# A change to a kernel

A Trainium2 kernel in Tile. Each change is traced through the code before it is run; then its result is given, and at the end why.

## The inputs

From the reference program:

~~~python
D_MODEL = 1024
BATCH = 1
SEQ = 512
DEPTH = 1
CHUNK = 64
D_MIX = D_MODEL
GROUP_W = D_MIX // 4
EPS = 1e-6
SB_HEADS = 4
SB_HEAD_DIM = GROUP_W // SB_HEADS
SB_BLOCK = 128
RG_WIDTH = GROUP_W
RG_BLOCKS = 4
RG_BLOCK_DIM = RG_WIDTH // RG_BLOCKS
RG_CONV = 4
RG_C = 8.0
HG_HEADS = 4
HG_DK = GROUP_W // HG_HEADS
HG_DV = GROUP_W // HG_HEADS
M2_HEADS = 4
M2_HEAD_DIM = GROUP_W // M2_HEADS
M2_GROUPS = 2
M2_STATE = 128
M2_CONV = 4
M2_CONV_DIM = GROUP_W + 2 * M2_GROUPS * M2_STATE
N_EXPERTS = 32
TOP_K = 4
D_FF = D_MODEL
SWIGLU_LIMIT = 7.0
SWIGLU_ALPHA = 1.702
MOE_BLOCK = 128
IN_WIDTHS = ([GROUP_W] * 3
             + [GROUP_W] * 2
             + [GROUP_W] * 4
             + [GROUP_W, M2_CONV_DIM, M2_HEADS])
D_IN = sum(IN_WIDTHS)
kernel_name = "hybrid_sb_rglru_hgrn2_ssd_moe"
_first_inputs = setup_inputs
_narrow_inputs = setup_inputs
~~~

The reference program's inputs, by name, type and shape:

~~~text
x: float32 [1, 512, 1024]
norm_mix_g: float32 [1, 1024]
w_in: float32 [1, 1024, 3332]
sb_norm_g: float32 [1, 256]
rg_conv_w: float32 [1, 4, 256]
rg_conv_b: float32 [1, 256]
rg_wa: float32 [1, 4, 64, 64]
rg_ba: float32 [1, 256]
rg_wx: float32 [1, 4, 64, 64]
rg_bx: float32 [1, 256]
rg_lambda: float32 [1, 256]
rg_norm_g: float32 [1, 256]
hg_lower_bounds: float32 [1, 256]
hg_norm_g: float32 [1, 256]
m2_conv_w: float32 [1, 4, 768]
m2_conv_b: float32 [1, 768]
m2_dt_bias: float32 [1, 4]
m2_a_log: float32 [1, 4]
m2_d: float32 [1, 4]
m2_norm_g: float32 [1, 256]
w_out: float32 [1, 1024, 1024]
norm_ffn_g: float32 [1, 1024]
router_w: float32 [1, 1024, 32]
router_b: float32 [1, 32]
moe_w_gu: float32 [1, 32, 1024, 2048]
moe_b_gu: float32 [1, 32, 2048]
moe_w_down: float32 [1, 32, 1024, 1024]
moe_b_down: float32 [1, 32, 1024]
final_norm_g: float32 [1024]
~~~

## The kernel

This version passes the check below. Parts that the changes do not touch are left out, as marked.

~~~python
import concourse.bass as bass
import concourse.tile as tile
from concourse import mybir
from concourse.bass import ds
from concourse.masks import make_identity
from concourse._compat import with_exitstack
from contextlib import ExitStack
from itertools import islice
import concourse._compat as _compat
def _quiet(msg, *args, **kwargs):
    pass
_compat.warn_once_per_call_stack = _quiet
# ... lines 13 to 17 left out
FR = mybir.dt.float32r
BF = mybir.dt.bfloat16
I32 = mybir.dt.int32
U32 = mybir.dt.uint32
AF = mybir.ActivationFunctionType
OP = mybir.AluOpType
PSUM = bass.MemoryType.PSUM
# ... lines 25 to 31 stand in the diff
       ("m2_conv_b", 6), ("m2_norm_g", 2), ("norm_ffn_g", 8)]
NE, NHV = 32, 13
LIMIT, ALPHA = 7.0, 1.702
RING = 8
NTB = 64
BIG, LL = 7, (0, 8, 15)
GA = [4] + [3] * 6 + [2] + [3] * 8
def moe_consts(tc, a, keep, ra, ident, gcol, bgu, bd):
# ... lines 40 to 58 left out
    nc.vector.tensor_tensor(pc[:, 4:5], pc[:, 4:5], pc[:, 3:4], op=OP.subtract)
    krow = c["krow"] = keep.tile([128, 32], F32, name="krow")
    nc.vector.tensor_scalar(krow, iota[:, 0:32], 0.0, -131072.0, op0=OP.is_equal, op1=OP.mult)
    nc.vector.tensor_tensor(krow, krow, iota[:, 0:32], op=OP.subtract)
# ... lines 63 to 69 left out
    nc.gpsimd.affine_select(tris, of, pattern=[[1, 128]], compare_op=OP.is_gt, fill=0.0, base=0, channel_multiplier=-1)
# ... lines 71 to 83 left out
def moe_biases(tc, a, bp, st):
# ... lines 85 to 87 left out
    bd = bp.tile([96, D], FR, tag="yS", name="bd")
# ... lines 89 to 95 left out
    for f in range(2):
# ... lines 97 to 99 left out
        g.tensor_tensor(b, b, bgu[:, cols], op=OP.subtract)
# ... lines 101 to 121 left out
class Router:
# ... lines 123 to 154 left out
    def bank(r):
        return r.mp.tile([128, 512], F32, name="m")
    def rstd_a(r, o, i_, scale):
        r.nc.scalar.activation(o, i_, AF.Ln, bias=r.eps, scale=scale)
        r.nc.scalar.activation(o, o, AF.Exp, scale=-0.5)
    def rstd_b(r, o, i_, scale, tmp):
        nc = r.nc
        nc.vector.tensor_scalar(i_, i_, scale, EPS, op0=OP.mult, op1=OP.add)
# ... lines 163 to 184 left out
        nc.scalar.activation(xh, h, AF.Square, accum_out=r.ssq[:, i:i + 1])
# ... lines 186 to 238 left out
    def tables(r):
# ... lines 240 to 251 left out
        sc = r.sc = rt.tile([96, 8], F32, name="sc")
# ... lines 253 to 258 left out
        PM = r.PM = rt.tile([96, NTB], F32, name="PM")
# ... lines 260 to 272 left out
    def more(r):
        nc, c, rt = r.nc, r.c, r.tb
        pc, iota, pk, PM, sc = c["pc"], c["iota"], r.pk, r.PM, r.sc
# ... lines 276 to 350 left out
def moe(ctx, tc, a, out, acc, c, ring, first, rt, mp, hp, s2p, bp, sp):
# ... lines 352 to 354 left out
    def bank():
# ... lines 356 to 358 left out
        def __init__(u, col, heavy, base=0):
# ... lines 360 to 411 left out
    def bias(us):
# ... lines 413 to 431 left out
    def gemm1(us, chunk, pre, k):
        W = chunk(k)
# ... lines 434 to 487 left out
    def gemm2(us, chunk, pre, f):
        W = down_tile(chunk, f)
        for u in us:
# ... lines 491 to 495 left out
            elif u.base:
                if f == 1:
                    act_t(u, 0, None)
                if f % 2:
                    for j in range(2):
                        W = down_tile(chunk, f - 1 + j)
# ... lines 502 to 528 left out
    def combine(u):
# ... lines 530 to 532 left out
        sc = pc[:, 0:1] if u.heavy else pc[:, 2:3] if u.base else pc[:, 1:2]
        nc.vector.tensor_scalar(S, p, sc, None, op0=OP.is_equal)
# ... lines 535 to 618 left out
    def loader(n):
        got = dict(enumerate(first)) if n == 0 else {}
        reg = None
        if n:
            col = seq[n][0].col
# ... lines 624 to 692 left out
    def final(after=None):
# ... lines 694 to 697 left out
        ws = []
        for j in range(0, NT, 2):
            for i in (j, j + 1):
                if after is not None:
                    after(i)
                o = wk.tile([128, D], F32, tag="av", name="fsq")
                nc.scalar.activation(o, acc[:, i, :], AF.Square, accum_out=fs[:, i:i + 1])
            v, ri, t_ = (fs[:, 4 * x + j:4 * x + j + 2] for x in range(3))
            rt.rstd_a(ri, v, 1.0 / D)
            ws.append((j, v, ri, t_))
        for j, v, ri, t_ in ws:
# ... lines 709 to 744 left out
def tile_kernel(ctx, tc, a, out):
    nc = tc.nc
    idp = ctx.enter_context(tc.tile_pool(name="idp", bufs=1))
    mp = ctx.enter_context(tc.tile_pool(name="mp", bufs=4, space=PSUM))
    mix_es = ctx.enter_context(ExitStack())
    ra_es = ctx.enter_context(ExitStack())
    mixtp = mix_es.enter_context(tc.tile_pool(name="mixtp", bufs=1))
    br_es = mix_es.enter_context(ExitStack())
    const = br_es.enter_context(tc.tile_pool(name="const", bufs=1))
    ps_es = mix_es.enter_context(ExitStack())
    ps = ps_es.enter_context(tc.tile_pool(name="ps", bufs=4, space=PSUM))
    proj_es = mix_es.enter_context(ExitStack())
    pre = ExitStack()
    prep = pre.enter_context(tc.tile_pool(name="prep", bufs=1))
    uw = proj_es.enter_context(tc.tile_pool(name="uw", bufs=1, side="right"))
    wst = proj_es.enter_context(tc.tile_pool(name="wst", bufs=3, side="right"))
    ctx.enter_context(tc.manual_schedule())
    def pbank():
        return ps.tile([128, 512], F32, name="p")
    def mbank():
        return mp.tile([128, 512], F32, name="m")
    xin = prep.tile([128, NT, D], F32, name="xin")
    for i in range(NT):
# ... lines 768 to 774 stand in the diff
            c0 = blocks[len(loaded)]
            w = wst.tile([128, KD, 260], F32, name="wnat")
            nc.sync.dma_start(w[:, :, 0:256], a["w_in"][0, :, c0:c0 + 256].rearrange("(k p) c -> p k c", p=128))
            if c0 == 512:
                nc.sync.dma_start(w[:, :, 256:260], a["w_in"][0, :, 3328:3332].rearrange("(k p) c -> p k c", p=128))
# ... lines 780 to 799 left out
        for hh in range(2):
            h = 2 * ti + hh
            nc.sync.dma_start(dcol[64 * hh:64 * hh + 64, ti:ti + 1], a["m2_d"][0:1, h:h + 1].to_broadcast([64, 1]))
    wab = const.tile([128, 4, 128], F32, name="wab")
# ... lines 804 to 807 left out
    tiny_t = const.tile([128, 1], F32, name="tiny_t")
    nc.gpsimd.memset(tiny_t, 2.0 ** -62)
    nc.gpsimd.memset(wab, 0.0)
    for ti in range(2):
        for hh in range(2):
            r = slice(64 * hh, 64 * hh + 64)
            nc.sync.dma_start(wab[r, ti, r], a["rg_wa"][0, 2 * ti + hh])
            nc.sync.dma_start(wab[r, 2 + ti, r], a["rg_wx"][0, 2 * ti + hh])
    uH = uw.tile([128, KD, T], FR, name="uH")
    uL = uw.tile([128, KD, T], FR, name="uL")
# ... lines 818 to 820 left out
    nc.scalar.preload_act_table_set("natural_log_exp_and_others")
    pk = [mbank() if k < 4 else pbank() for k in range(KD - 1)]
# ... lines 823 to 825 left out
    for i in range(NT):
        scr = prep.tile([128, D], F32, name="scr", bufs=2)
        ri = rst[:, i:i + 1]
        nc.scalar.activation(scr, xin[:, i, :], AF.Square, accum_out=ssq[:, i:i + 1])
        nc.scalar.activation(ri, ssq[:, i:i + 1], AF.Ln, bias=eps_t, scale=1.0 / D)
        nc.scalar.activation(ri, ri, AF.Exp, scale=-0.5)
        xs.append(prep.tile([128, D], F32, name="xs", bufs=4))
# ... lines 833 to 835 left out
    pg = pbank()
    nc.tensor.transpose(pg[:, :KD], prow0, ident[:KD, :KD])
    nc.vector.tensor_copy(gmix, pg[:, :KD])
    def split_w(w):
        m, n = w.shape[1:]
        wh = wst.tile([128, 1040], FR, name="wh")[:, :m * n].rearrange("p (m n) -> p m n", m=m)
        wl = wst.tile([128, 1040], FR, name="wl")[:, :m * n].rearrange("p (m n) -> p m n", m=m)
        nc.scalar.activation(wh, w, AF.Copy)
        nc.vector.tensor_tensor(wl, w, wh.bitcast(F32), op=OP.subtract)
# ... lines 845 to 847 left out
    class Item:
# ... lines 849 to 865 left out
        def mm(s, half):
            if half == 0 or s.tok is not None:
                s.p = mbank()
            for k in (range(KD) if s.tok is not None else range(4 * half, 4 * half + 4)):
                for q in range(3):
                    u_ = uL if q == 1 else uH
                    if s.tok is None:
                        nc.tensor.matmul(s.p, s.ws[q // 2][:, k, :], u_[:, k, :], start=(k == 0 and q == 0),
                                         stop=(k == KD - 1 and q == 2))
                    else:
                        i = s.tok
                        nc.tensor.matmul(s.p[:, :s.n], u_[:, k, 128 * i:128 * i + 128], s.ws[k // 4][q // 2][:, k % 4, :],
                                         start=(k == 0 and q == 0), stop=(k == KD - 1 and q == 2))
    def split_ahead():
        def room(m):
            held = sum(items[x].parts() for x in range(st_["i"], m))
            for x in range(st_["i"]):
                if items[x].tok is not None and items[x].block == items[st_["i"]].block:
                    return 3 - held - (2 if items[x].j == 0 else 0)
            return 3 - held
        while st_["split"] < min(len(items), st_["i"] + 3) and items[st_["split"]].parts() <= room(st_["split"]):
            items[st_["split"]].split()
            st_["split"] += 1
    def steps():
        while st_["i"] < len(items):
            n = st_["i"]
            s = items[n]
            s.mm(0)
# ... lines 894 to 897 left out
            if s.tok is None:
                s.mm(1)
# ... lines 900 to 903 left out
    def fill(n=1):
        for _ in range(n):
            next(filler, None)
    raw = {}
    def to_raw(name, sl, scale=None):
        def f(s):
            if name not in raw:
                raw[name] = t4(name)
            if scale is None:
                nc.scalar.activation(raw[name][:, sl, :], s.p, AF.Copy)
            else:
                nc.scalar.activation(raw[name][:, sl, :], s.p, AF.Copy, scale=scale)
        return f
    def conv_to(name, sl, xp, wname, nti, bname, j):
        def f(s):
            if name not in raw:
                raw[name] = t4(name)
            dst = raw[name][:, sl, :]
            x_ = xpads[xp][:, 0:T + 3]
            nc.scalar.activation(x_[:, 3:], s.p, AF.Copy)
            nc.scalar.activation(dst, s.p, AF.Identity, bias=col(bname, j), scale=col(wname, 3 * nti + j))
            for k in range(3):
                nc.vector.scalar_tensor_tensor(dst, x_[:, k:k + T], col(wname, k * nti + j), dst, op0=OP.mult, op1=OP.add)
        return f
    def v_dt(s):
        if "va" not in raw:
            raw["va"] = t4("va")
        nc.scalar.activation(raw["va"].rearrange("p i (b c) -> p (i b) c", b=2)[:, s.tok, :], s.p[:, 0:256], AF.Copy)
        nc.vector.tensor_tensor(dtr[:, s.tok, :], s.p[:, 256:260], dtb[:, 0, :], op=OP.add)
    def v_i(s):
        if "vi" not in raw:
            raw["vi"] = t4("vi")
        nc.scalar.activation(raw["vi"].rearrange("p i (b c) -> p (i b) c", b=2)[:, s.tok, :], s.p[:, 0:256], AF.Copy)
    def add(block, *evacs):
        for j, e in enumerate(evacs):
# ... lines 939 to 952 stand in the diff
        if k == 1:
            pk.append(pbank())
            for i in range(NT):
                xT(pk[7], i, 7)
        g = gmix[:, k:k + 1]
        nc.scalar.activation(uH[:, k, :], pk[k], AF.Copy, scale=g)
        nc.vector.scalar_tensor_tensor(uL[:, k, :], pk[k], g, uH[:, k, :].bitcast(F32), op0=OP.mult, op1=OP.subtract)
# ... lines 960 to 968 left out
    nc.gpsimd.affine_select(tri, ones, pattern=[[1, 128]], compare_op=OP.is_ge, fill=0.0, base=0,
                            channel_multiplier=-1)
    restart = const.tile([128, T], F32, name="restart")
    nc.gpsimd.memset(restart, 1.0)
    nc.gpsimd.memset(restart.rearrange("p (c j) -> p c j", j=128)[:, :, 0:1], 0.0)
# ... lines 974 to 979 left out
    def masks():
        nc.vector.tensor_tensor(xx, ii, jj, op=OP.bitwise_xor)
        for lv in (0, 1, 2, 3, 4):
            sh = prep.tile([128, 128], I32, name="sh", bufs=2)
# ... lines 984 to 989 left out
    mixp = br_es.enter_context(tc.tile_pool(name="mixp", bufs=1))
    def t4(name):
        return mixp.tile([128, 2, T], F32, tag="t4", bufs=T4, name=name)
    def t2(name):
        return mixp.tile([128, T], F32, tag="t2", bufs=4, name=name)
    dtr = mixp.tile([128, NT, 4], F32, name="dtr")
    xpads = [mixp.tile([128, T + 4], F32, name=f"xpad{i}") for i in range(2)]
    for xp in xpads:
        nc.gpsimd.memset(xp[:, 0:3], 0.0)
    fill(4)
    pps = pbank()
# ... lines 1001 to 1005 left out
    def col(name, j):
        return par[:, pcol[name] + j:pcol[name] + j + 1]
    AO = (0, 512, None, 896)
    fill(8)
    qT, kT = raw["qT"], raw["kT"]
    units = [(i, hp) for i in range(NT) for hp in range(2)]
    A = [dict(i=i, hp=hp, W=128 * (i + 1)) for i, hp in units]
    aT = []
    def a_z(u):
        i, hp, W = u["i"], u["hp"], u["W"]
        u["p"] = []
        for hh in range(2):
            b = 64 * hh
            p = pbank()
            nc.tensor.matmul(p[:, :W], qT[b:b + 64, hp, 128 * i:128 * i + 128], kT[b:b + 64, hp, :W], start=True, stop=True)
            u["p"].append(p)
    def a_evac(u):
        i, W = u["i"], u["W"]
        u["z"] = z = t4("z")
        for hh in range(2):
            nc.scalar.activation(z[:, hh, :W], u["p"][hh][:, :W], AF.Copy)
        nc.gpsimd.affine_select(z[:, :, 128 * i:W], z[:, :, 128 * i:W], pattern=[[0, 2], [-1, 128]],
                                compare_op=OP.is_gt, fill=-1e5, base=0, channel_multiplier=1)
    def a_keep(u):
        W = u["W"]
        zz = u["z"][:, :, :W]
        u["el"], u["cc"] = t4("el"), t4("cc")
        ee = u["el"][:, :, :W]
        nc.vector.scalar_tensor_tensor(ee, zz, -1.0, zz, op0=OP.mult, op1=OP.min)
        nc.scalar.activation(ee, ee, AF.Exp)
        nc.scalar.activation(ee, ee, AF.Ln, bias=1.0)
        nc.vector.tensor_scalar(u["cc"][:, :, :W], zz, 0.0, None, op0=OP.max)
    def a_scan(u):
        for hh in range(2):
            r_ = lambda t_: t_[:, hh, :u["W"]][:, ::-1]
            nc.vector.tensor_tensor_scan(r_(u["cc"]), r_(u["cc"]), r_(u["el"]), 0.0, op0=OP.add, op1=OP.add)
    def a_exp(u):
        zz = u["z"][:, :, :u["W"]]
        nc.vector.tensor_tensor(zz, zz, u["cc"][:, :, :u["W"]], op=OP.subtract)
        nc.scalar.activation(zz, zz, AF.Exp)
    def ablk(h, j, lo, n):
        return aT[4][:, 256 * h + lo:256 * h + lo + n] if j == 2 else aT[h][:, AO[j] + lo:AO[j] + lo + n]
    def a_tr(u):
        if not aT:
            aT.extend(t4(f"aT{h}").rearrange("p a b -> p (a b)") for h in range(5))
        i = u["i"]
        for hh in range(2):
            p = pbank()
            for j in range(i + 1):
                nc.tensor.transpose(p[:, 128 * j:128 * j + 128], u["z"][:, hh, 128 * j:128 * j + 128], ident)
            for j in range(i + 1):
                o = ablk(2 * u["hp"] + hh, j, 128 * (i - j), 128)
                if hh:
                    nc.vector.tensor_copy(o, p[:, 128 * j:128 * j + 128])
                else:
                    nc.scalar.activation(o, p[:, 128 * j:128 * j + 128], AF.Copy)
    def side(g, n=1):
# ... lines 1063 to 1070 stand in the diff
            sqs.append(t2("sq"))
            nc.scalar.activation(sqs[-1], o, AF.Square)
        yield
        for j, o in enumerate(os):
            if not (mats == "all" and j):
                p = bank()
                if mats == "all":
                    for q, sq in enumerate(sqs):
                        nc.tensor.matmul(p, ones, sq, start=q == 0, stop=q == len(sqs) - 1)
                else:
                    nc.tensor.matmul(p, mats, sqs[j], start=True, stop=True)
                yield
                rr = t2("rr")
                nc.scalar.activation(rr, p, AF.Ln, bias=eps_t, scale=1.0 / cnt)
                nc.scalar.activation(rr, rr, AF.Exp, scale=-0.5)
            m = t2("mm")
# ... lines 1087 to 1094 stand in the diff
    lbx = par[:, c0:c0 + 2]
    nc.vector.tensor_tensor(lb[:, 0, :], lbx, lbx, op=OP.subtract)
    nc.scalar.activation(lb[:, 0, :], lb[:, 0, :], AF.Exp)
    nc.vector.reciprocal(lb[:, 1, :], lb[:, 0, :])
    nc.vector.tensor_tensor(lb[:, 0, :], lb[:, 0, :], lb[:, 1, :], op=OP.mult)
    nc.vector.tensor_tensor(lb[:, 0, :], lb[:, 0, :], lb[:, 0, :], op=OP.subtract)
    nc.vector.tensor_scalar(lb[:, 1, :], lb[:, 0, :], -1.0, 1.0, op0=OP.mult, op1=OP.add)
# ... lines 1102 to 1104 left out
    def d_small():
        dv = dtr.rearrange("p i h -> p (i h)")
        nc.vector.scalar_tensor_tensor(de, dv, -1.0, dv, op0=OP.mult, op1=OP.min)
        nc.scalar.activation(de, de, AF.Exp)
        nA = dtb[:, 2, :]
        nc.scalar.activation(nA, dtb[:, 1, :], AF.Exp)
        yield
        nc.vector.tensor_scalar(dw_, de, 1.0, None, op0=OP.add)
        nc.scalar.activation(dl, dw_, AF.Ln)
        nc.vector.tensor_scalar(ddw, dw_, -1.0, None, op0=OP.add)
        nc.vector.tensor_scalar(dz0, ddw, 0.0, None, op0=OP.is_equal)
        nc.vector.tensor_tensor(ddw, ddw, dz0, op=OP.add)
        nc.vector.reciprocal(ddw, ddw)
        yield
        nc.vector.tensor_tensor(dl, dl, dz0, op=OP.add)
        nc.vector.tensor_tensor(dl, dl, ddw, op=OP.mult)
        nc.vector.tensor_tensor(dl, dl, de, op=OP.mult)
        nc.vector.scalar_tensor_tensor(dt, dv, 0.0, dl, op0=OP.max, op1=OP.add)
        nc.vector.scalar_tensor_tensor(da.rearrange("p (i h) -> p i h", h=4), dt.rearrange("p (i h) -> p i h", h=4), -1.0,
                                       nA[:, None, :].to_broadcast([128, NT, 4]), op0=OP.mult, op1=OP.mult)
        yield
        p = mbank()
        nc.tensor.matmul(p[:, 0:16], tri, da, start=True, stop=True)
        nc.tensor.matmul(p[:, 16:32], ones, da, start=True, stop=True)
        yield
        nc.vector.tensor_copy(cs, p[:, 0:16])
        nc.vector.tensor_copy(tot, p[:, 16:32])
        nc.vector.tensor_tensor(rem, tot, cs, op=OP.subtract)
        nc.vector.tensor_tensor(rem2[:, 0:12], rem[:, 0:12], tot[:, 4:16], op=OP.add)
        nc.vector.tensor_tensor(rem3[:, 0:8], rem2[:, 0:8], tot[:, 8:16], op=OP.add)
        yield
        p = mbank()
        nc.tensor.transpose(p[:16, 0:128], cs, ident)
        yield
        nc.vector.tensor_copy(csT, p[:16, 0:128])
        yield
    def rg_const():
        lam = raw["lam"] = mixp.tile([128, 3, 2], F32, name="lam")
        c = pcol["rg_lambda"]
        lx = par[:, c:c + 2]
        nc.vector.scalar_tensor_tensor(lam[:, 0, :], lx, -1.0, lx, op0=OP.mult, op1=OP.min)
        nc.scalar.activation(lam[:, 0, :], lam[:, 0, :], AF.Exp)
        w, dw, z0 = (mixp.tile([128, 2], F32, name=f"lw{i}") for i in range(3))
        l = lam[:, 1, :]
        nc.vector.tensor_scalar(w, lam[:, 0, :], 1.0, None, op0=OP.add)
        nc.scalar.activation(l, w, AF.Ln)
        yield
        nc.vector.tensor_scalar(dw, w, -1.0, None, op0=OP.add)
        nc.vector.tensor_scalar(z0, dw, 0.0, None, op0=OP.is_equal)
        nc.vector.tensor_tensor(l, l, z0, op=OP.add)
        nc.vector.tensor_tensor(dw, dw, z0, op=OP.add)
        nc.vector.reciprocal(dw, dw)
        nc.vector.tensor_tensor(l, l, dw, op=OP.mult)
        nc.vector.tensor_tensor(l, l, lam[:, 0, :], op=OP.mult)
        nc.vector.tensor_scalar(w, lx, 0.0, -1.0, op0=OP.min, op1=OP.mult)
        nc.vector.tensor_tensor(l, l, w, op=OP.add)
# ... lines 1161 to 1261 stand in the diff
            dd = t4("dd")
            G_ = bl(cG)
            nc.vector.tensor_tensor(bl(dd), G_, G_[:, :, m - 1:m].to_broadcast([128, T // m, 2 * m]), op=OP.subtract)
            nc.scalar.activation(ex.rearrange("p i (b j) -> p (i b) j", j=m), bl(dd)[:, :, m:], AF.Exp)
            nc.scalar.activation(ey.rearrange("p i (b j) -> p (i b) j", j=m), bl(dd)[:, :, :m], AF.Exp, scale=-1.0)
        return ex, ey
    def c_qk(lv, ex, ey):
        if lv == 0:
            ev = lambda t_: t_.rearrange("p i (b two) -> p i b two", two=2)
            nc.gpsimd.tensor_copy(ev(Q)[:, :, :, 0], ev(cq)[:, :, :, 0])
            nc.gpsimd.tensor_copy(ev(K)[:, :, :, 0], ev(ck)[:, :, :, 0])
            nc.vector.tensor_tensor(ev(Q)[:, :, :, 1], ev(cq)[:, :, :, 1], ex, op=OP.mult)
            nc.vector.tensor_tensor(ev(K)[:, :, :, 1], ev(ck)[:, :, :, 1], ey, op=OP.mult)
        else:
            m = 1 << lv
# ... lines 1277 to 1282 stand in the diff
            for hh in range(2):
                p = pbank()
                pv = p.rearrange("p (x t) -> p x t", t=128)
                b = 64 * hh
                for c2 in range(2):
                    for ti in range(2):
                        t0 = 128 * (2 * cp + c2)
                        nc.tensor.matmul(pv[:, 2 * c2 + ti, :], K[b:b + 64, ti, t0:t0 + 128], Q[b:b + 64, ti, t0:t0 + 128],
                                         start=True, stop=True)
                out_.append((sc[hh][:, cp], pv))
        return out_
    def c_post(lv, out_):
        for dst, pv in out_:
# ... lines 1296 to 1299 left out
            elif lv == 5:
                nc.scalar.activation(dst[0:32, :, 32:64], pv[0:32, :, 32:64], AF.Copy)
                nc.scalar.activation(dst[64:96, :, 96:128], pv[64:96, :, 96:128], AF.Copy)
            else:
                nc.scalar.activation(dst[0:64, :, 64:128], pv[0:64, :, 64:128], AF.Copy)
    LT = []
    LO = lambda h, j, lo, n: LT[4][:, 256 * h + lo:256 * h + lo + n] if j == 2 else LT[h][:, AO[j] + lo:AO[j] + lo + n]
    def d_decay(h):
        pr = mbank()
# ... lines 1309 to 1312 left out
        for j in range(NT):
            nc.vector.tensor_scalar(LO(h, j, 0, 128), pr[:, 128 * j:128 * j + 128], cs[:, 4 * j + h:4 * j + h + 1], 0.0,
                                    op0=OP.subtract, op1=OP.min)
        for j in range(NT):
            for i in range(j + 1, NT):
                bias = (rem, rem2, rem3)[i - j - 1]
                nc.scalar.activation(LO(h, j, 128 * (i - j), 128), pr[:, 128 * i:128 * i + 128], AF.Exp,
                                     bias=bias[:, 4 * j + h:4 * j + h + 1])
        for j in range(NT):
            nc.scalar.activation(LO(h, j, 0, 128), LO(h, j, 0, 128), AF.Exp)
            nc.gpsimd.affine_select(LO(h, j, 0, 128), LO(h, j, 0, 128), pattern=[[1, 128]], compare_op=OP.is_ge,
                                    fill=0.0, base=0, channel_multiplier=-1)
        yield
    def decays():
# ... lines 1327 to 1335 stand in the diff
    b4 = lambda t_: t_.rearrange("p i (c j) -> p (i c) j", j=128)
    for lv in range(7):
        o_ = c_mm(lv)
        if lv < 6:
            c_qk(lv + 1, *exy)
        c_post(lv, o_)
        if lv < 5:
# ... lines 1343 to 1349 stand in the diff
            ring = ctx.enter_context(tc.tile_pool(name="ring", bufs=RING, side="right"))
            s2p = ctx.enter_context(tc.tile_pool(name="s2p", bufs=6, side="right"))
            won = []
            for k in range(0, KD, 2):
                w = ring.tile([128, 2048], F32, name="wch")
                nc.sync.dma_start(w.rearrange("p (j f) -> p j f", j=2),
                                  a["w_out"][0, 128 * k:128 * k + 256, :].rearrange("(j p) f -> p j f", p=128))
                won += [w[:, 0:1024], w[:, 1024:2048]]
            for _ in range(3):
                w = ring.tile([128, 2048], F32, name="wch")
                LT.extend((w[:, 0:1024], w[:, 1024:2048]))
# ... lines 1361 to 1366 stand in the diff
            nc.vector.tensor_tensor(b4(dl_), b4(cG)[:, :, 127:128].to_broadcast([128, 8, 128]), b4(cG), op=OP.subtract)
            nc.scalar.activation(dl_, dl_, AF.Exp)
            side(sL, 4)
        if lv == 5:
            nc.vector.tensor_copy(gl, eG.rearrange("p i (c j) -> p i c j", j=128)[:, :, :, 127])
            nc.vector.tensor_tensor(dl_, dl_, ck, op=OP.mult)
            nc.vector.tensor_tensor(eG, eG, cq, op=OP.mult)
            qh = eG
            side(sL, 4)
        fill(1)
    def wo_half(n, c2, keep):
        if keep is not None:
            if c2 == 0:
                keep.append(ring.tile([128, 2048], FR, tag="wch", name="wos"))
            woH, woL = (keep[-1][:, 1024 * c2 + 512 * x:1024 * c2 + 512 * x + 512] for x in range(2))
        else:
            woH = s2p.tile([128, 512], FR, tag="s2", name="woH")
            woL = s2p.tile([128, 512], FR, tag="s2", name="woL")
        w = won[n][:, 512 * c2:512 * c2 + 512]
        nc.scalar.activation(woH, w, AF.Copy)
# ... lines 1387 to 1400 stand in the diff
                yield
            while m <= n - (lag(n) if lag else 0) or n == N - 1 and m < N:
                wo_mm(ps_[1][todo[m][1]], i0 + 1, todo[m][0], todo[m][1], *ws[m])
                m += 1
                if n == N - 1 and lag is not None:
# ... lines 1406 to 1424 stand in the diff
    def d_score(g, j):
        n = T - 128 * j
        p = mbank()
        nc.tensor.matmul(p[:, :n], xc[2 + g][:, 128 * j:128 * j + 128], xc[4 + g][:, 128 * j:], start=True, stop=True)
        return p
    def d_loop():
        pscore = d_score(0, 0)
        for i2 in range(2):
            p = mbank()
            for i in range(2):
                for ti in range(2):
                    nc.tensor.transpose(p[:, 256 * i + 128 * ti:256 * i + 128 * ti + 128],
                                        xc[ti][:, 128 * (2 * i2 + i):128 * (2 * i2 + i) + 128], ident)
# ... lines 1438 to 1441 left out
        for x, (g, j) in enumerate(gj):
            n = T - 128 * j
            if j == 0:
                po = mbank()
# ... lines 1446 to 1454 left out
            if j == NT - 1:
                if g == 0:
                    raw["y"] = t4("y")
                y = raw["y"][:, g, :]
                nc.vector.scalar_tensor_tensor(y, xc[g], dcol[:, g:g + 1], po, op0=OP.mult, op1=OP.add)
                nc.vector.tensor_tensor(y, y, zg[:, g, :], op=OP.mult)
# ... lines 1461 to 1463 left out
    oC = [pbank(), pbank()]
    for c in range(NT):
        t0 = 128 * c
        if c < NT - 1:
            pt = pbank()
# ... lines 1469 to 1471 left out
            nc.scalar.activation(kn, pt[:, 0:256], AF.Copy)
        for ti in range(2):
            for hh in range(2):
                h = 2 * ti + hh
                o = oC[ti][64 * hh:64 * hh + 64, t0:t0 + 128]
                nc.tensor.matmul(o, vi[:, c, 64 * h:64 * h + 64], sc[hh][:, c // 2, 2 * (c % 2) + ti, :],
                                 start=True, stop=c == 0)
            if c:
                for hh in range(2):
# ... lines 1481 to 1487 stand in the diff
            for ti in range(2):
                for hh in range(2):
                    h = 2 * ti + hh
                    nc.tensor.matmul(pu[64 * hh:64 * hh + 64, 64 * ti:64 * ti + 64], kn[:, 64 * h:64 * h + 64],
                                     vi[:, c, 64 * h:64 * h + 64], start=True, stop=True)
            for ti in range(2):
                if c == 0:
                    nc.vector.tensor_copy(st[:, ti, :], pu[:, 64 * ti:64 * ti + 64])
                else:
# ... lines 1497 to 1513 stand in the diff
    ps_es.close()
    br_es.close()
    hp = ctx.enter_context(tc.tile_pool(name="hp", bufs=2, space=PSUM))
    accp = ctx.enter_context(tc.tile_pool(name="accp", bufs=1, side="right"))
    tb = ctx.enter_context(tc.tile_pool(name="tb", bufs=1, side="right"))
    ra = ra_es.enter_context(tc.tile_pool(name="ra", bufs=1, side="right"))
# ... lines 1520 to 1522 left out
    side(th0, 100)
# ... lines 1524 to 1529 left out
    hh_ = [hp.tile([128, 1024], F32, name="h") for _ in range(2)]
    pb = [[h_[:, 0:512], h_[:, 512:1024]] for h_ in hh_]
    th1 = wo_steps(pb, 2, lambda n: min(LAG, 3 + 2 * ((n + 2) // 4)))
    side(th1, 2)
    residual(pa[0], 0)
    residual(pa[1], 1)
    t0, t1 = rt.tile(0), rt.tile(1)
    g0 = rt.gather0()
    for n in range(14):
        side(th1)
        if n % 2:
            side(t0)
            if n > 1:
                side(t1)
    side(t0, 100)
    side(t1, 100)
    residual(pb[0], 2)
    t2_, t3_ = rt.tile(2), None
    for x in ORD:
        if x == "w":
            side(th1)
        elif x == "a":
            side(t2_)
        elif x == "g":
            side(g0)
        elif x == "r":
            side(th1, 100)
            mix_es.close()
            sp = ctx.enter_context(tc.tile_pool(name="sp", bufs=3))
            while len(first) < RING - 1:
                first.append(moe_chunk(nc, ring, a, None, len(first)))
            h3 = hp.tile([128, 1024], F32, name="h")
            t3_ = rt.tile(3, [h3[:, 0:512], h3[:, 512:1024]])
            residual(pb[1], 3)
        else:
            side(t3_)
    while len(first) < RING:
        first.append(moe_chunk(nc, ring, a, None, len(first)))
    ra_es.close()
    moe(tc, a, out, acc, mc, ring, first, rt, mp, hp, s2p, bp, sp)
_INS = ["x", "norm_mix_g", "w_in", "sb_norm_g", "rg_conv_w", "rg_conv_b", "rg_wa", "rg_ba", "rg_wx", "rg_bx",
        "rg_lambda", "rg_norm_g", "hg_lower_bounds", "hg_norm_g", "m2_conv_w", "m2_conv_b", "m2_dt_bias", "m2_a_log",
        "m2_d", "m2_norm_g", "w_out", "norm_ffn_g", "router_w", "router_b", "moe_w_gu", "moe_b_gu", "moe_w_down",
        "moe_b_down", "final_norm_g"]
def kernel(**inputs):
    import numpy as _np
    import concourse.bacc as _bacc
    from concourse.bass_utils import run_bass_kernel_spmd as _run
# ... lines 1578 to 1588 left out
~~~

## The check

Each version is built for the chip and then run in the instruction-level simulator with its race detector on. The run must end, and the outputs must be finite and agree with the reference within bounds. A version can fail by a data race, a semaphore race, a deadlock, NaN or inf, wrong values, a read of memory that it has not written, or a refusal by the build. The simulator fills memory that was never written with NaN and refuses most reads of bytes that still belong to an earlier tile. Tile gives a tile its slot at its first write; tiles of one tag take their slots in the order in which the code first writes them, while other ready work may be reordered; a deadlock over slots is found when the kernel is built.

## Change 1, to the kernel above

~~~diff
--- before.py
+++ after.py
@@ -25,7 +25,8 @@
 T, D, KD, NT = 512, 1024, 8, 4
 EPS = 1e-6
 T4 = 17
-LAG = 8
+LAG = 5
+AH0, AH1 = 2, 2
 ORD = 'wawgwgwawgawgwarbabbabggbbgg'
 PAR = [("sb_norm_g", 2), ("rg_conv_w", 8), ("rg_conv_b", 2), ("rg_ba", 2), ("rg_bx", 2),
        ("rg_lambda", 2), ("rg_norm_g", 2), ("hg_lower_bounds", 2), ("hg_norm_g", 2), ("m2_conv_w", 24),
@@ -768,7 +769,7 @@
         nc.sync.dma_start(xin[:, i, :], a["x"][0, 128 * i:128 * (i + 1), :])
     prow0 = prep.tile([KD, 128], F32, name="prow0")
     nc.sync.dma_start(prow0, a["norm_mix_g"].rearrange("o (r p) -> (o r) p", p=128))
-    blocks = [0, 256, 512, 1536, 1280, 1792, 2048, 768, 1024, 2304, 2560, 2816, 3072]
+    blocks = [0, 256, 1536, 1280, 512, 768, 1024, 2304, 2048, 1792, 2560, 2816, 3072]
     loaded = []
     def load_block():
         if len(loaded) < len(blocks):
@@ -939,14 +940,14 @@
             items.append(Item(block, j, e, j if len(evacs) == 4 else None))
     add(0, to_raw("qT", 0, 0.125), to_raw("qT", 1, 0.125))
     add(1, to_raw("kT", 0), to_raw("kT", 1))
-    add(2, v_dt, v_dt, v_dt, v_dt)
-    add(3, to_raw("cf", 0), to_raw("cf", 1))
-    add(4, to_raw("cq", 0), to_raw("cq", 1))
-    add(5, v_i, v_i, v_i, v_i)
-    add(6, to_raw("cg", 0), to_raw("cg", 1))
-    add(7, *(conv_to("bx", j, j, "rg_conv_w", 2, "rg_conv_b", j) for j in range(2)))
-    add(8, to_raw("bg", 0), to_raw("bg", 1))
-    add(9, to_raw("zg", 0), to_raw("zg", 1))
+    add(2, to_raw("cf", 0), to_raw("cf", 1))
+    add(3, to_raw("cq", 0), to_raw("cq", 1))
+    add(4, v_dt, v_dt, v_dt, v_dt)
+    add(5, *(conv_to("bx", j, j, "rg_conv_w", 2, "rg_conv_b", j) for j in range(2)))
+    add(6, to_raw("bg", 0), to_raw("bg", 1))
+    add(7, to_raw("zg", 0), to_raw("zg", 1))
+    add(8, to_raw("cg", 0), to_raw("cg", 1))
+    add(9, v_i, v_i, v_i, v_i)
     for x in range(3):
         add(10 + x, *(conv_to(f"xc{x}", j, j, "m2_conv_w", 6, "m2_conv_b", 2 * x + j) for j in range(2)))
     for k in range(KD):
@@ -1063,8 +1064,11 @@
         for _ in range(n):
             if next(g, "end") == "end":
                 return
-    mH = mixtp.tile([128, KD, T], FR, name="mH")
-    mL = mixtp.tile([128, KD, T], FR, name="mL")
+    mHL = [[mixtp.tile([128, 4, T], FR, name=f"m{x}") for x in "HL"], None]
+    def m_(x, k):
+        return mHL[k // 4][x][:, k % 4, :]
+    def bt(name):
+        return mixtp.tile([128, 4, T], F32, tag="mcd", bufs=2, name=name)
     def norm_out(os, mats, cnt, gname, k0, gates=None, bank=mbank):
         sqs = []
         for o in os:
@@ -1087,8 +1091,8 @@
             nc.vector.scalar_tensor_tensor(m, o, col(gname, j), rr, op0=OP.mult, op1=OP.mult)
             if gates is not None:
                 nc.vector.tensor_tensor(m, m, gates[j], op=OP.mult)
-            nc.scalar.activation(mH[:, k0 + j, :], m, AF.Copy)
-            nc.vector.tensor_tensor(mL[:, k0 + j, :], m, mH[:, k0 + j, :].bitcast(F32), op=OP.subtract)
+            nc.scalar.activation(m_(0, k0 + j), m, AF.Copy)
+            nc.vector.tensor_tensor(m_(1, k0 + j), m, m_(0, k0 + j).bitcast(F32), op=OP.subtract)
             yield
     lb = const.tile([128, 2, 2], F32, name="lb")
     c0 = pcol["hg_lower_bounds"]
@@ -1161,101 +1165,13 @@
         nc.vector.tensor_scalar(lam[:, 2, :], l, 8.0, None, op0=OP.mult)
         nc.vector.tensor_scalar(lam[:, 1, :], lam[:, 2, :], -1.0, None, op0=OP.mult)
         yield
-    sD, rc = d_small(), rg_const()
-    a_z(A[0])
-    a_evac(A[0])
-    for n in range(8):
-        u = A[n]
-        if n < 7:
-            a_z(A[n + 1])
-        a_keep(u)
-        fill(2)
-        a_scan(u)
-        if n < 7:
-            a_evac(A[n + 1])
-        a_exp(u)
-        fill(1)
-        if n:
-            a_tr(A[n - 1])
-        side(sD)
-        side(rc)
-    cf, cq = raw["cf"], raw["cq"]
-    nc.scalar.activation(cf, cf, AF.Sigmoid)
-    sg = t4("sg")
-    nc.scalar.activation(sg, cq, AF.Sigmoid)
-    fill(1)
-    a_tr(A[7])
-    for j in range(2):
-        nc.vector.tensor_scalar(cf[:, j, :], cf[:, j, :], lb[:, 1, j:j + 1], lb[:, 0, j:j + 1], op0=OP.mult, op1=OP.add)
-    ck, cG = t4("ck"), t4("cG")
-    nc.gpsimd.tensor_scalar(ck, cf, -1.0, 1.0, op0=OP.mult, op1=OP.add)
-    nc.vector.tensor_tensor(cq, cq, sg, op=OP.mult)
-    fill(1)
-    nc.scalar.preload_act_table_set("natural_log_exp_and_others")
-    for j in range(2):
-        nc.scalar.activation(cf[:, j, :], cf[:, j, :], AF.Ln, bias=tiny_t)
-        nc.vector.tensor_tensor_scan(cG[:, j, :], restart, cf[:, j, :], 0.0, op0=OP.mult, op1=OP.add)
-    va = raw["va"].rearrange("p i (b c) -> p (i b) c", b=2)
-    oA = t4("oA")
-    for hp in range(2):
-        p = pbank()
-        for j in range(NT):
-            for hh in range(2):
-                h = 2 * hp + hh
-                nc.tensor.matmul(p[64 * hh:64 * hh + 64, 128 * j:], va[:, j, 64 * h:64 * h + 64],
-                                 ablk(h, j, 0, T - 128 * j), start=j == 0, stop=j == NT - 1)
-        nc.scalar.activation(oA[:, hp, :], p, AF.Copy)
-    nA = norm_out([oA[:, 0, :], oA[:, 1, :]], "all", 256, "sb_norm_g", 0)
-    cg = raw["cg"]
-    vi = raw["vi"].rearrange("p i (b c) -> p (i b) c", b=2)
-    def b_all():
-        bx, bg, lam = raw["bx"], raw["bg"], raw["lam"]
-        t1 = t4("t1")
-        nc.scalar.activation(t1, bg, AF.Square)
-        nc.vector.tensor_scalar(t1, t1, 0.044715, 1.0, op0=OP.mult, op1=OP.add)
-        nc.vector.tensor_tensor(t1, t1, bg, op=OP.mult)
-        yield
-        brr, big, bth = t4("brr"), t4("big"), t4("bth")
-        for j in range(2):
-            for x, (o, bn) in enumerate(((brr, "rg_ba"), (big, "rg_bx"))):
-                p = mbank()
-                nc.tensor.matmul(p, wab[:, 2 * x + j, :], bx[:, j, :], start=True, stop=True)
-                nc.scalar.activation(o[:, j, :], p, AF.Sigmoid, bias=col(bn, j))
-        yield
-        for j in range(2):
-            nc.scalar.activation(bth[:, j, :], brr[:, j, :], AF.Tanh, scale=lam[:, 2, j:j + 1])
-        nc.scalar.activation(t1, t1, AF.Sigmoid, scale=1.5957691216057308)
-        nc.vector.tensor_tensor(big, big, bx, op=OP.mult)
-        nc.vector.tensor_tensor(bg, bg, t1, op=OP.mult)
-        yield
-        for j in range(2):
-            nc.scalar.activation(brr[:, j, :], brr[:, j, :], AF.Exp, scale=lam[:, 1, j:j + 1])
-        mu = t4("mu")
-        nc.vector.tensor_tensor(mu, brr, brr, op=OP.mult)
-        nc.vector.scalar_tensor_tensor(bth, mu, 1.0, bth, op0=OP.add, op1=OP.mult)
-        yield
-        nc.scalar.activation(bth, bth, AF.Sqrt)
-        nc.scalar.preload_act_table_set("natural_log_exp_and_others")
-        yield
-        nc.vector.memset(bth[:, :, 0:1], 1.0)
-        nc.vector.tensor_tensor(big, big, bth, op=OP.mult)
-        for j in range(2):
-            nc.vector.tensor_tensor_scan(bth[:, j, :], brr[:, j, :], big[:, j, :], 0.0, op0=OP.mult, op1=OP.add)
-        yield
-        nc.vector.tensor_tensor(bth, bth, bg, op=OP.mult)
-        raw["hs"] = bth
-        yield
-    sc = [t4(f"sc{hh}").rearrange("p a (x t) -> p a x t", t=128) for hh in range(2)]
-    Q, K = t4("qb"), t4("kb")
-    for tt_ in (Q, K):
-        nc.gpsimd.memset(tt_, 0.0)
     def c_dec(lv):
         ex = t2("ex").rearrange("p (i b) -> p i b", i=2)
         ey = t2("ey").rearrange("p (i b) -> p i b", i=2)
         if lv == 0:
             ev = lambda t_: t_.rearrange("p i (b two) -> p i b two", two=2)
-            nc.scalar.activation(ex, ev(cf)[:, :, :, 1], AF.Exp)
-            nc.scalar.activation(ey, ev(cf)[:, :, :, 1], AF.Exp, scale=-1.0)
+            nc.scalar.activation(ex, ev(cG)[:, :, :, 1], AF.Exp)
+            nc.scalar.activation(ey, ev(cG)[:, :, :, 1], AF.Exp, scale=-1.0)
         else:
             m = 1 << lv
             bl = lambda t_: t_.rearrange("p i (b j) -> p (i b) j", j=2 * m)
@@ -1277,6 +1193,98 @@
             bl = lambda t_: t_.rearrange("p i (b j) -> p (i b) j", j=2 * m)
             nc.vector.tensor_tensor(bl(Q)[:, :, m:], bl(cq)[:, :, m:], ex.rearrange("p i (b j) -> p (i b) j", j=m), op=OP.mult)
             nc.vector.tensor_tensor(bl(K)[:, :, :m], bl(ck)[:, :, :m], ey.rearrange("p i (b j) -> p (i b) j", j=m), op=OP.mult)
+    sD, rc = d_small(), rg_const()
+    a_z(A[0])
+    a_evac(A[0])
+    for n in range(8):
+        u = A[n]
+        if n < 7:
+            a_z(A[n + 1])
+        a_keep(u)
+        fill(2)
+        a_scan(u)
+        if n < 7:
+            a_evac(A[n + 1])
+        a_exp(u)
+        fill(1)
+        if n:
+            a_tr(A[n - 1])
+        side(sD)
+        side(rc)
+        if n == 2:
+            cf, cq = raw["cf"], raw["cq"]
+            nc.scalar.activation(cf, cf, AF.Sigmoid)
+            nc.scalar.activation(cq, cq, AF.Silu)
+            nc.scalar.preload_act_table_set("natural_log_exp_and_others")
+            fill(2)
+            cG = t4("cG")
+            for j in range(2):
+                nc.vector.tensor_scalar(cf[:, j, :], cf[:, j, :], lb[:, 1, j:j + 1], lb[:, 0, j:j + 1], op0=OP.mult, op1=OP.add)
+        if n == 3:
+            nc.scalar.activation(cG, cf, AF.Ln, bias=tiny_t)
+            nc.gpsimd.tensor_scalar(cf, cf, -1.0, 1.0, op0=OP.mult, op1=OP.add)
+        if n == 4:
+            exy = c_dec(0)
+        if n == 5:
+            for j in range(2):
+                nc.vector.tensor_tensor_scan(cG[:, j, :], restart, cG[:, j, :], 0.0, op0=OP.mult, op1=OP.add)
+    ck = cf
+    fill(1)
+    a_tr(A[7])
+    Q, K = t4("qb"), t4("kb")
+    for tt_ in (Q, K):
+        nc.gpsimd.memset(tt_, 0.0)
+    c_qk(0, *exy)
+    exy = c_dec(1)
+    fill(1)
+    va = raw["va"].rearrange("p i (b c) -> p (i b) c", b=2)
+    oA = t4("oA")
+    for hp in range(2):
+        p = pbank()
+        for j in range(NT):
+            for hh in range(2):
+                h = 2 * hp + hh
+                nc.tensor.matmul(p[64 * hh:64 * hh + 64, 128 * j:], va[:, j, 64 * h:64 * h + 64],
+                                 ablk(h, j, 0, T - 128 * j), start=j == 0, stop=j == NT - 1)
+        nc.scalar.activation(oA[:, hp, :], p, AF.Copy)
+    nA = norm_out([oA[:, 0, :], oA[:, 1, :]], "all", 256, "sb_norm_g", 0)
+    cg = raw["cg"]
+    vi = raw["vi"].rearrange("p i (b c) -> p (i b) c", b=2)
+    def b_all():
+        bx, bg, lam, zg = raw["bx"], raw["bg"], raw["lam"], raw["zg"]
+        b0, b1 = bt("b0"), bt("b1")
+        brr, big, bth, mu = b0[:, 0:2, :], b0[:, 2:4, :], b1[:, 0:2, :], b1[:, 2:4, :]
+        for j in range(2):
+            for x, (o, bn) in enumerate(((brr, "rg_ba"), (big, "rg_bx"))):
+                p = mbank()
+                nc.tensor.matmul(p, wab[:, 2 * x + j, :], bx[:, j, :], start=True, stop=True)
+                nc.scalar.activation(o[:, j, :], p, AF.Sigmoid, bias=col(bn, j))
+        for j in range(2):
+            nc.scalar.activation(bth[:, j, :], brr[:, j, :], AF.Tanh, scale=lam[:, 2, j:j + 1])
+        nc.scalar.preload_act_table_set("natural_log_exp_and_others")
+        nc.gpsimd.tensor_tensor(big, big, bx, op=OP.mult)
+        yield
+        nc.scalar.activation(zg, zg, AF.Silu)
+        nc.scalar.activation(cg, cg, AF.Silu)
+        nc.scalar.activation(bg, bg, AF.Gelu_apprx_tanh)
+        nc.scalar.preload_act_table_set("natural_log_exp_and_others")
+        yield
+        for j in range(2):
+            nc.scalar.activation(brr[:, j, :], brr[:, j, :], AF.Exp, scale=lam[:, 1, j:j + 1])
+        nc.gpsimd.tensor_tensor(mu, brr, brr, op=OP.mult)
+        nc.vector.scalar_tensor_tensor(bth, mu, 1.0, bth, op0=OP.add, op1=OP.mult)
+        yield
+        nc.scalar.activation(bth, bth, AF.Sqrt)
+        nc.scalar.preload_act_table_set("natural_log_exp_and_others")
+        nc.vector.memset(bth[:, :, 0:1], 1.0)
+        nc.gpsimd.tensor_tensor(big, big, bth, op=OP.mult)
+        yield
+        for j in range(2):
+            nc.vector.tensor_tensor_scan(bth[:, j, :], brr[:, j, :], big[:, j, :], 0.0, op0=OP.mult, op1=OP.add)
+        nc.gpsimd.tensor_tensor(bth, bth, bg, op=OP.mult)
+        yield
+        yield from norm_out([bth[:, 0, :], bth[:, 1, :]], "all", 256, "rg_norm_g", 2)
+    sc = [t4(f"sc{hh}").rearrange("p a (x t) -> p a x t", t=128) for hh in range(2)]
     def c_mm(lv):
         out_ = []
         for cp in range(2):
@@ -1327,9 +1335,7 @@
         for h in range(4):
             yield from d_decay(h)
     sL = decays()
-    exy = c_dec(0)
-    c_qk(0, *exy)
-    exy = c_dec(1)
+    sB = b_all()
     side(nA)
     fill(1)
     gl = mixp.tile([128, 2, NT], F32, name="gl")
@@ -1343,7 +1349,9 @@
             exy = c_dec(lv + 2)
         fill(1)
         side(nA)
-        fill(2)
+        fill(1)
+        side(sB)
+        fill(1)
         if lv == 3:
             fill(100)
             proj_es.close()
@@ -1361,6 +1369,11 @@
             hg = ring.tile([128, 2048], F32, name="wch")
             bp = ctx.enter_context(tc.tile_pool(name="bp", bufs=1, side="right"))
         if lv == 4:
+            zg, xcs = raw["zg"], [raw[f"xc{x}"] for x in range(3)]
+            xc = [xcs[i // 2][:, i % 2, :] for i in range(6)]
+            for x in (1, 2, 0):
+                nc.scalar.activation(xcs[x], xcs[x], AF.Silu)
+            nc.scalar.preload_act_table_set("natural_log_exp_and_others")
             eG = t4("eG")
             nc.scalar.activation(eG, cG, AF.Exp)
             dl_ = t4("dd")
@@ -1387,14 +1400,14 @@
         nc.vector.tensor_tensor(woL, w, woH.bitcast(F32), op=OP.subtract)
         return woH, woL
     def wo_mm(p, i, k, c2, woH, woL):
-        for q, (mm, ww) in enumerate(((mH, woH), (mH, woL), (mL, woH))):
-            nc.tensor.matmul(p, mm[:, k, 128 * i:128 * i + 128], ww, start=(k == 0 and q == 0), stop=(k == KD - 1 and q == 2))
+        for q, (x, ww) in enumerate(((0, woH), (0, woL), (1, woH))):
+            nc.tensor.matmul(p, m_(x, k)[:, 128 * i:128 * i + 128], ww, start=(k == 0 and q == 0), stop=(k == KD - 1 and q == 2))
     def wo_steps(ps_, i0, lag=None):
         todo = [(k, c2) for k in range(KD) for c2 in range(2)]
         N = len(todo)
         ws, keep, m = [], None if lag is None else [], 0
         for n in range(N):
-            while len(ws) < min(n + 2, N):
+            while len(ws) < min(n + 1 + (AH0 if lag is None else AH1), N):
                 ws.append(wo_half(*todo[len(ws)], keep))
             wo_mm(ps_[0][todo[n][1]], i0, todo[n][0], todo[n][1], *ws[n])
             if n == N - 1 and lag is not None:
@@ -1406,19 +1419,8 @@
                     yield
             if n < N - 1 or lag is None:
                 yield
-    zg, xcs = raw["zg"], [raw[f"xc{x}"] for x in range(3)]
-    xc = [xcs[i // 2][:, i % 2, :] for i in range(6)]
-    sB = b_all()
-    for x in (1, 2, 0):
-        sg = t4("sg")
-        nc.scalar.activation(sg, xcs[x], AF.Sigmoid)
-        nc.vector.tensor_tensor(xcs[x], xcs[x], sg, op=OP.mult)
-    for g_ in (zg, cg):
-        sg = t4("sg")
-        nc.scalar.activation(sg, g_, AF.Sigmoid)
-        nc.gpsimd.tensor_tensor(g_, g_, sg, op=OP.mult)
     bgu, bd = moe_biases(tc, a, bp, hg)
-    side(sB)
+    side(sB, 100)
     st = mixp.tile([128, 2, 64], F32, name="st")
     xd = t4("xd").rearrange("p a (b h c) -> p (a b) h c", b=2, c=64)
     oD = []
@@ -1481,7 +1483,6 @@
                     b = 64 * hh
                     o = oC[ti][b:b + 64, t0:t0 + 128]
                     nc.tensor.matmul(o, st[b:b + 64, ti, :], qh[b:b + 64, ti, t0:t0 + 128], start=False, stop=True)
-        side(sB)
         side(dD)
         if c < NT - 1:
             pu = pbank()
@@ -1497,17 +1498,14 @@
                     nc.vector.scalar_tensor_tensor(st[:, ti, :], st[:, ti, :], gl[:, ti, c:c + 1],
                                                    pu[:, 64 * ti:64 * ti + 64], op0=OP.mult, op1=OP.add)
         side(dD)
-    side(sB)
     side(dD, 100)
-    side(sB, 100)
-    hs = raw["hs"]
+    mHL[1] = [mixtp.tile([128, 4, T], FR, tag="mcd", bufs=2, name=f"m{x}2") for x in "HL"]
     pa = [[mbank() for _ in range(2)] for _ in range(2)]
     th0 = wo_steps(pa, 0)
-    nB = norm_out([hs[:, 0, :], hs[:, 1, :]], "all", 256, "rg_norm_g", 2, bank=pbank)
     nC = norm_out(oC, blk64, 64, "hg_norm_g", 4, gates=[cg[:, 0, :], cg[:, 1, :]], bank=pbank)
     nD = norm_out(oD, ones, 128, "m2_norm_g", 6, bank=pbank)
     first = []
-    for g in (nB, nC, nD):
+    for g in (nC, nD):
         for _ in range(5):
             side(g)
             side(th0)
~~~

### Trace

1. The diff, in order.
   - Constants: `LAG` 8 to 5, and new `AH0, AH1 = 2, 2`.
   - `blocks` and the `add` calls: cf and cq move before v_dt, then bx, bg, zg, cg, v_i.
   - `mH`/`mL` become `mHL`, two halves. The second half shares tag "mcd" (bufs=2) with `bt` tiles.
   - `norm_out` writes `m_(x, k)`.
   - `c_dec` and `c_qk` move up. The cf, cq and cG work moves into the A loop at n = 2, 3, 4, 5. `ck = cf`, and level 0 reads `cG`.
   - `b_all` is rewritten on b0/b1, with Silu, Gelu and more gpsimd work. It now runs inside the level loop and includes its own norm.
   - xc uses Silu at lv 4. `wo_mm` indexes through `m_`, and `wo_steps` looks one further ahead.
   - The sB sides in the C loop go, and `nB` goes.

2. Block order against loads. `blocks` is now 0, 256, 1536, 1280, 512, 768, 1024, 2304, 2048, 1792, and so on. `add(2)` is cf (1536), `add(3)` cq (1280), `add(4)` v_dt (512), `add(5)` bx (768), `add(6)` bg (1024), `add(7)` zg (2304), `add(8)` cg (2048), `add(9)` v_i (1792). These are the same columns as before for each name. `if c0 == 512` still adds the dt columns to the v_dt block. Consistent.

3. How many `fill` steps does an item take? Lines 894-897 and 900-903 are left out. The visible code runs `s.mm(0)` and then, for feature items only, `s.mm(1)`. The natural reading is two steps per feature item and one per token item.
   - Test by total: 11 two-item blocks give 44 and two token blocks give 8, so 52. The old code filled 12 + 24 + 2 + 1 + 3*4 = 51 before level 3 and reached `fill(100)` there, which fits.
   - Test by one step per item: 30 items would be finished by n = 5, so all thirteen raw t4 tiles would be live beside aT and z, el, cc. That is over 17.
   - Two steps per feature item stands.

4. New step numbers: qT 1-4, kT 5-8, cf 9-12, cq 13-16, v_dt 17-20, bx 21-24, bg 25-28, zg 29-32, cg 33-36, v_i 37-40, xc 41-52. The printed fills before the A loop are `fill(4)` and `fill(8)`, so 12.

5. Name lookups. `raw["cf"], raw["cq"]` at n = 2 come after 12 + 9 = 21 steps, with both done at 17. `raw["vi"]` comes after 12 + 24 + 2 + 1 + 1 = 40, and the first v_i evacuation is step 38. `raw["cg"]` and `raw["zg"]` exist by then. No KeyError.

6. `dtr`. Its only printed writer is `v_dt`: `nc.vector.tensor_tensor(dtr[:, s.tok, :], s.p[:, 256:260], ...)`, now steps 18 to 21. Its reader is `d_small`, whose first part runs `nc.vector.scalar_tensor_tensor(de, dv, -1.0, dv, ...)` with `dv = dtr.rearrange(...)`. When is that issued?
   - `side(sD)` stands in the loop body for every n and is unchanged. At n = 0 the fills are 12 + 2 + 1 = 15.
   - In the old order v_dt was steps 9 to 12, so all four token slices were written before `side(sD)` at n = 0.
   - In the new order step 15 is inside cq, and no slice of `dtr` has been written when `de` is computed.
   - The next `side(sD)`, at n = 1, follows step 18. The `dv` read in `dt = max(dv, 0) + dl` comes at n = 2 after 21. Only the first read is early, but it covers all 16 columns.

7. Can Tile repair this? Dependencies are tracked from the order in which accesses are traced. A read traced before the write gets no edge from it; the later write waits for the read instead. `dtr` is a fresh mixp tile with no memset among the printed lines. The read therefore meets a tile that has never been written. Six more hidden fill steps would be needed before n = 0 to avoid it. Lines 1001-1005 are not printed, but the counts in step 3 leave no sign of such fills.

8. t4 slots (17). At n = 5, after `a_keep`: q, k, cf, cq, va, bx, bg, cG is 8. aT has 4, since `aT[4]` is first written by `a_tr(A[4])`. With z4, z5, el, cc that makes 16, and zg at step 31 makes 17. At n = 7: cf, cq, va, bx, bg, cG, zg, cg is 8, aT is 5, and z6, z7, el, cc give 17. The first v_i evacuation is step 38, the `fill(1)` after `a_scan(A[7])` and `a_exp(A[7])`. `a_scan(A[7])` frees el7 on VectorE, so it asks for no eighteenth.

9. t2 (4 slots): ex and ey with sq, sq, later ex, ey, rr, mm, peak at 4. The new norm in `sB` starts at lv 5, when no new ex/ey is made. Fits.

10. "mcd": b0 and b1 are last read in sB, finished by `side(sB, 100)`. `mHL[1]` is set afterwards and first written by nC. th0 reaches k = 4 at n = 8, after nC's five sides have written it. Ordered.

11. `wo_steps`: with AH0 = 2 three pairs are live, six s2p tiles of 6. th1's ring tiles peak at 5 live, with 3 slots free plus those released from `won`. Holds.

12. Level 0 reads `cG` before the scan at n = 5 overwrites it; `c_dec(0)` is at n = 4, so Tile orders the overwrite after it. `ck = cf` is written at n = 3 after the Ln reads cf. Sound.

13. Weighing: the early read of `dtr` follows from the unchanged `side(sD)` at n = 0 against v_dt at steps 17-20, and it holds on every schedule. The t4 slots at n = 7 are tight but suffice. The forecast is a read of never-written memory by `d_small`, whose NaN would otherwise spread into dt and da.

Verdict before the run: it reads memory that it has not written, or goes out of bounds (chance of passing: 13 in 100).

### Result

The version read memory that it had not written, or went out of bounds.

~~~text
RuntimeError: Attempt to read data for sbuf tensor dtr_279 (id: 55) accessed memory that's potentially conflicting with
  - xin_81 (line 767, id: 6)
~~~

## Trying a fix

Step 6 of the trace found this. The tensor `dtr_279` in the message is the tile read by `d_small` through `dv`, and `xin_81` from line 767 is the earlier tile whose bytes it meets. A repair must start `sD` after all four `v_dt` items; delaying the reader keeps the new block order.

~~~diff
--- before.py
+++ after.py
@@ -1210,5 +1210,6 @@
         if n:
             a_tr(A[n - 1])
-        side(sD)
+        if n > 2:
+            side(sD, 2)
         side(rc)
         if n == 2:
~~~

By the guard at n = 3 the printed fills come to 26, past step 21, so every slice of `dtr` is written before its first read. The seven parts of `d_small` end at n = 6, before `cs` and `csT` are needed. PSUM tiles of `mbank` are held over fewer fills than four. What remains is the tight t4 count at n = 7, where 17 of 17 slots are held. Chance of passing: 52 in 100.

The patched version passed the check.

The run confirms that starting `sD` at n = 3 is enough; the patched version was not run on a chip. The patch cures the fault and keeps the new block order. Its cost is that no part of `d_small` is traced in the trips n = 0 to 2; two parts are traced in each of the trips n = 3 to 5 and the seventh at n = 6 instead. Putting the `v_dt` items back before cf and cq would be another place, at the price of that reorder. The tight t4 count at n = 7 caused no deadlock.

## Why change 1 failed

Tile orders accesses as the code traces them, so a write traced after a read cannot feed it. Before the change the 15 fills up to `side(sD)` at n = 0 already covered `v_dt`, at steps 9 to 12 (two steps per feature item is inferred from unprinted lines).

A chip would be harmed too (not run): by the code alone, `de` would come from stale bytes while `dt` later uses the true `dv`.

The trace in hindsight. The forecast was right. Step 6 decided it, and step 7 supplied the reason that no dependency saves the read.

Steps 3 and 4 rest on unprinted lines for two steps per feature item; the results agree with them. Step 8 found all 17 t4 slots in use at n = 7. The patched version keeps those t4 lines and passed, so they were no fault there. Step 13 was wrong on one detail: it expected NaN from never-written memory, but the simulator refused the read first, because the bytes could still belong to an earlier tile, so the read would meet stale values.

To carry over. When work that fills a tile through a stepped generator is reordered, count the steps up to each reader driven by another generator: every slice that a read covers must be written, in code order, before that read.
